# A change to a kernel

A Trainium2 kernel in raw Bass. Each change is traced through the code before it is run; then its result is given, and at the end why.

## The inputs

From the reference program:

~~~python
D_MODEL = 1024
BATCH = 1
SEQ = 512
DEPTH = 1
GRID_W = 64
CTX_LEN = 256
MIX_W = D_MODEL
NA_HEADS = 8
NA_HEAD_DIM = 64
NA_W = NA_HEADS * NA_HEAD_DIM
NA_KH = 8
NA_KW = 16
SGU_GROUPS = 8
SGU_W = MIX_W - NA_W
SGU_GROUP_DIM = SGU_W // SGU_GROUPS
SGU_CHUNK = 128
IN_COLS = 3 * NA_W + 2 * SGU_W
N_GROUPS = 4
EXPERTS_PER_GROUP = 4
N_EXPERTS = N_GROUPS * EXPERTS_PER_GROUP
TOP_K = 2
D_EXPERT = D_MODEL // 2
N_MOD = 6
EPS = 1e-6
DEPTH_2 = 2
D_MIX = D_MODEL
D_CONV = D_MIX // 4
D_LRU = D_MIX // 4
D_ATTN = D_MIX // 2
CONV_KERNEL = 31
LRU_HEADS = 4
LRU_HEAD_DIM = D_LRU // LRU_HEADS
LRU_CONV = 4
LRU_C = 8.0
HEAD_DIM = 64
N_Q_HEADS = D_ATTN // HEAD_DIM
N_KV_HEADS = 2
GQA_REP = N_Q_HEADS // N_KV_HEADS
KV_DIM = N_KV_HEADS * HEAD_DIM
WINDOW = 128
BLOCK = 128
REL_BUCKETS = 32
REL_MAX_DIST = 128
D_FF = 2816
ALPHA = (2.0 * DEPTH_2) ** 0.25
BETA = (8.0 * DEPTH_2) ** -0.25
LN_EPS = 1e-5
D_IN = 2 * D_CONV + 2 * D_LRU + D_ATTN + 2 * KV_DIM
def setup_inputs(seed=0):
    out = dict(first_inputs(seed))
    for name, value in second_inputs(seed + 1).items():
        if name != "x":
            out[name + "_2"] = value
    return out
def setup_inputs(seed=0):
    import zlib
    import numpy as np
    out = dict(_drawn_inputs(seed))
    spreads = {}
    factors = {'q_gain': 8.0,
     'k_gain': 8.0,
     'rpb': 8.0,
     'sgu_ln': 200.0,
     'sgu_b': 200.0,
     'out_gain': 16.587,
     'rg_b': 200.0,
     're_b': 200.0,
     'conv_dw_b_2': 8.0,
     'conv_ln_g_2': 3.138,
     'conv_ln_b_2': 8.0,
     'lru_conv_b_2': 3.857,
     'lru_ba_2': 64.0,
     'lru_bx_2': 31.638,
     'attn_sinks_2': 23.436,
     'rg_w': 2.889,
     're_w': 3.533,
     'w1': 2.746,
     'rel_bias_2': 2.782}
    for name, (base, spread) in spreads.items():
        noise = np.random.default_rng([zlib.crc32(name.encode()), seed]).standard_normal(out[name].shape)
        drawn = base * np.exp(spread * noise) if base else spread * noise
        out[name] = __import__('jax').numpy.asarray(drawn.astype(out[name].dtype))
    for name, factor in factors.items():
        out[name] = (out[name] * factor).astype(out[name].dtype)
    return out
~~~

## The kernel

This version passes the check below. Parts that the changes do not touch are left out, as marked.

~~~python
import concourse.bass as bass
from concourse import mybir
from contextlib import ExitStack
import numpy as np
import math
f32 = mybir.dt.float32
f32r = mybir.dt.float32r
ALU = mybir.AluOpType
ACT = mybir.ActivationFunctionType
AX = mybir.AxisListType
ds = bass.ds
P = 128
SEQ = 512
D = 1024
KC = D // P
TB = SEQ // P
HALF = 512
LAYERS = 2
D_FF = 2816
FC = D_FF // P
# ... lines 21 to 23 left out
N_DOWN = FC
# ... lines 25 to 29 left out
CONV_K = 31
LRU_K = 4
LRU_C = 8.0
QH = 8
BAND = 2 * P
NEG = -1e30
REL_BUCKETS = 32
REL_MAX_DIST = 128
DIST = 3 * P
# ... lines 39 to 45 left out
RP = 2 * GRID - 1
NDR = 15
# ... lines 48 to 52 left out
GROUPS, EPG, EXPERTS = 4, 4, 16
D_EXP = 512
MAX_BLOCKS = 23
# ... lines 56 to 60 left out
        self.at, self.pairs, self.slot = at, pairs, at % 2
# ... lines 62 to 67 left out
        self.nc, self.A, self.PS = nc, A, PS
        self.rows = nc.dram_tensor("dist_rows", [QH, P, DIST], f32, kind="Internal").ap()
# ... lines 70 to 72 left out
        self.loaded, self.widened, self.product, self.ready, self.stored = [sem("dist_" + n) for n in ("loaded", "widened", "product", "ready", "stored")]
# ... lines 74 to 94 left out
def shared(nc, ctx):
    S = Shared()
    sb = lambda n, shape, dt=f32: ctx.enter_context(nc.sbuf_tensor(n, shape, dt))
    sem = lambda n: ctx.enter_context(nc.semaphore(n))
    S.xtok = sb("xtok", [P, TB, D])
    S.xT_hi = sb("xT_hi", [P, KC, SEQ], f32r)
    S.xT_lo = sb("xT_lo", [P, KC, SEQ], f32r)
    S.raw = sb("w_raw", [P, 4, D])
    S.whi = sb("w_part_hi", [P, 2, D], f32r)
    S.wlo = sb("w_part_lo", [P, 2, D], f32r)
    S.ident = sb("identity", [P, P])
    S.PS = ctx.enter_context(nc.psum_tensor("PS", [P, 8, 512], f32))
    S.w_loaded = [sem("w_loaded0"), sem("w_loaded1")]
    S.w_hi, S.w_lo, S.w_used = sem("w_hi_ready"), sem("w_lo_ready"), sem("w_used")
    return S
def first_block(nc, ctx0, S, A, stop=None):
    xtok, xT_hi, xT_lo, raw, whi, wlo, ident, PS = S.xtok, S.xT_hi, S.xT_lo, S.raw, S.whi, S.wlo, S.ident, S.PS
    w_loaded, w_hi, w_lo, w_used = S.w_loaded, S.w_hi, S.w_lo, S.w_used
    ctx = ctx0.enter_context(ExitStack())
# ... lines 114 to 117 left out
    def sb(c, n, shape, dt=f32):
        return c.enter_context(nc.sbuf_tensor(n, shape, dt))
    def load_tile(sp, t, src):
        if t.plus(-1) > 0:
            sp.wait_ge(w_lo, t.plus(-1))
        sp.dma_start(raw[:, t.slot, :].rearrange("p (a n) -> p a n", n=src.shape[-1]), src).then_inc(w_loaded[t.slot], 16)
    def split_hi(t):
        nc.scalar.wait_ge(w_loaded[t.slot], t.loads())
        if t.plus(-1) > 0:
            nc.scalar.wait_ge(w_used, t.plus(-1))
        nc.scalar.activation(whi[:, t.slot, :], raw[:, t.slot, :], ACT.Copy).then_inc(w_hi, 1)
    def split_lo(t):
        nc.vector.wait_ge(w_hi, t.plus(1))
        nc.vector.tensor_tensor(wlo[:, t.slot, :], raw[:, t.slot, :], whi[:, t.slot, :].bitcast(f32), ALU.subtract).then_inc(w_lo, 1)
    def product(out, a, a_at, b, b_at, first, last):
        nc.tensor.matmul(out, a[0][a_at], b[0][b_at], start=first, stop=False)
        nc.tensor.matmul(out, a[0][a_at], b[1][b_at], start=False, stop=False)
        return nc.tensor.matmul(out, a[1][a_at], b[0][b_at], start=False, stop=last)
    W = (whi, wlo)
    XT = (xT_hi, xT_lo)
# ... lines 138 to 144 left out
    ys = nc.dram_tensor("expert_rows", [MAX_BLOCKS * P, D], f32, kind="Internal").ap()
    xs_rows = nc.dram_tensor("slot_rows", [(MAX_BLOCKS + 1) * P, D], f32, kind="Internal").ap()
# ... lines 147 to 187 left out
        def _(pool):
            nc.gpsimd.memset(sc4[:, :, 2:4], 0.0)
            nc.gpsimd.memset(eps6[:, :], EPS)
            pool.drain().then_inc(s_rps, 1)
        @block.scalar
        def _(act):
            def rows_out(n):
                act.wait_ge(a_used, KC * (n + 1) - WHOLE)
                nc.scalar.activation(five_rows[0:4, n, :], PS[0:4, rows_bank[n]:rows_bank[n] + 2, :].rearrange("p a n -> p (a n)"), ACT.Copy).then_inc(s_rows, 1)
# ... lines 197 to 292 left out
    hsum = sb(proj, "head_sums", [P, 3, TB * 8])
# ... lines 294 to 302 left out
        kc, of_ctx = i % KC, i // KC
# ... lines 304 to 307 left out
        src, b, s, (hi, _), full = chunk(i)
# ... lines 309 to 314 left out
        nc.scalar.activation(hi, src, ACT.Identity, bias=b, scale=s).then_inc(hi1, 1)
    def modulate_dve(dve, i):
        src, b, s, (hi, lo), full = chunk(i)
# ... lines 318 to 337 left out
        first = 4 * ((n // 4 + 1) % 2) + (2 if n >= 20 else 0)
# ... lines 339 to 582 left out
    S.distance_rows = DistanceRows(nc, raw, sem, A, PS)
# ... lines 584 to 597 left out
        half, kp = n // 4, MERGE_ROWS[n % 4]
# ... lines 599 to 805 left out
        def _(pool):
            nc.gpsimd.memset(sqb[:, 0:2, :], 0.0).then_inc(s_z2, 1)
            pool.wait_ge(s_z2, 1)
            pool.dma_start(xs_rows.rearrange("(j p) d -> p j d", p=P),
                           sqb[:, 0:2, :].rearrange("p a n -> p (a n)").unsqueeze(1).to_broadcast([P, MAX_BLOCKS + 1, D])).then_inc(s_xsz, 16)
            pool.wait_ge(s_xsz, 16)
        @block.sync
        def _(sp):
            for n in range(2, 8):
                w_out_tile(sp, n)
            for k, row in enumerate((1, 0)):
                sp.wait_ge(w_lo, N_WIN + 7 + k)
                sp.dma_start(raw[:, k, :], late_rows[row, :].partition_broadcast(P)).then_inc(s_late_in, 16)
            sp.wait_ge(s_late_in, 32)
# ... lines 820 to 894 left out
            def transposes(i):
                kc = MERGE_ORDER[i]
                src = ug if kc >= 4 else ona
                for b in range(TB):
                    to = PS[:, 4 + i % 4, b * P:(b + 1) * P] if kc >= 4 else PS[:, 4 + i % 4, :].rearrange("p (r b c) -> p b r c", b=TB, r=NB_ROWS)[:, b]
                    last = nc.tensor.transpose(to, src[:, b, (kc % 4) * P:(kc % 4 + 1) * P], ident[:, :])
                last.then_inc(tr5, 1)
# ... lines 902 to 930 left out
    moe = ExitStack()
    hf = sb(moe, "h_ffn", [P, TB, D])
    slots = sb(moe, "slots", [P, 2, TB])
    slot_i = sb(moe, "slot_index", [P, 2, TB], mybir.dt.int32)
    gates = sb(moe, "gates", [P, 2, TB])
    gf_row = sb(moe, "gf_row", [P, D])
    plan = sb(moe, "plan", [P, 32], mybir.dt.int32)
    RAW, PART, FIRST, NT = 12, 6, 8, 12
    raw_more = sb(moe, "expert_w_raw", [P, RAW - 4, D])
# ... lines 940 to 946 stand in the diff
    def load_down(sp, s, e, k):
        src = A["w2"][0, e, k * P:(k + 1) * P, :].rearrange("a (k p) n -> p (a k) n", p=P)
        sp.dma_start(e_raw(s).rearrange("p (a n) -> p a n", n=D), src).then_inc(e_ld[s % RAW], 16)
    xs_tok = sb(moe, "slot_tokens", [P, D])
# ... lines 951 to 957 stand in the diff
        sem("ex_" + n) for n in ("hi", "lo", "used", "rows_scattered", "rows_loaded", "rows_tr", "rows_hi", "rows_lo", "silu", "hid", "tr",
                                 "hT_hi", "hT_lo", "y", "store", "all_stored")]
    e_half, e_half_hi, e_half_lo = [sem("ex_first_half_" + n) for n in ("tr", "hi", "lo")]
    class At:
        def __init__(self, j, n, back=0, turns=None):
# ... lines 963 to 966 left out
            done = n + 1 if self.first else FIRST + n + 1
# ... lines 968 to 970 left out
    def tail(engine):
        near, last = [engine.value_load(plan[0:1, at:at + 1], min_val=EXPERTS - 2, max_val=MAX_BLOCKS) for at in (26, 25)]
        return lambda n: At(None, n, turns=near), lambda n: At(None, n, turns=last), last
    def wait_lo(engine, t):
        engine.wait_ge(e_lo, t.done)
    def expert_lo(t):
        nc.vector.wait_ge(e_hi, t.done)
        nc.vector.tensor_tensor(e_wlo(t.slot), e_raw(t.slot), e_whi(t.slot).bitcast(f32), ALU.subtract).then_inc(e_lo, 1)
    def scatter(i):
        k, b = i // TB, i % TB
        nc.gpsimd.indirect_dma_start(out=xs_rows[:, :], out_offset=bass.IndirectOffsetOnAxis(ap=slot_i[:, k, b:b + 1], axis=0), in_=hf[:, b, :], in_offset=None).then_inc(e_sc, 16)
# ... lines 982 to 989 left out
    lower = sb(rt, "before", [P, P])
# ... lines 991 to 1008 left out
    with nc.Block() as block:
        @block.sync
        def _(sp):
            for d, n in ((rw[:, :, :], "router_w"), (lower[:, :], "before"), (first4[:, :], "first4"), (jrow[:, :], "jrow")):
# ... lines 1013 to 1025 stand in the diff
            nc.gpsimd.memset(ones[:, :], 1.0)
            nc.gpsimd.memset(unit16[:, :], 1.0)
# ... lines 1028 to 1033 left out
        def _(act):
            def expert_hi(n):
                t = At(0, n)
                act.wait_ge(e_ld[t.slot % RAW], t.loads)
                nc.scalar.activation(e_whi(t.slot), e_raw(t.slot), ACT.Copy).then_inc(e_hi, 1)
            for kc in range(0, KC, 2):
                act.wait_ge(q_tr, kc + 1)
                nc.scalar.activation(hfT[:, kc, :], PS[:, kc, :], ACT.Copy).then_inc(q_ev, 1)
# ... lines 1042 to 1086 left out
        def _(dve):
# ... lines 1088 to 1204 left out
            TT(gates[:, 1, :], gates[:, 0, :], r1[:, 2, :], ALU.mult)
            for n in range(2, 4):
                expert_lo(At(0, n))
            dve.wait_ge(gf_loaded, 16)
# ... lines 1209 to 1427 stand in the diff
UP_HEAD = 4
TAIL = 8
FFN_TILES, FFN_USES = 66, 82
DOWN_SECOND = [0, 1, 2, 3, 6, 7, 4, 5]
# ... lines 1432 to 1434 left out
CUT = SEQ // 2
class Part:
    def __init__(self, n, hi, lo, used, free, first=0, turns=0):
        self.n, self.hi, self.lo = n, hi, lo
        self.made = n + 1 + 4 * turns
        self.room = n - 3 + 4 * turns
        self.loads = 16 * (n // 4 + 1) + 16 * turns
        self.used, self.first = used + 4 * turns, first
        self.free = free + 4 * turns if free else None
def second_block(nc, ctx, S, A, out):
    xtok, xT_hi, xT_lo, ident, PS = S.xtok, S.xT_hi, S.xT_lo, S.ident, S.PS
    whi, wlo = S.whi, S.wlo
    def sem(n):
        return ctx.enter_context(nc.semaphore(n))
    def sb(c, n, shape, dt=f32):
        return c.enter_context(nc.sbuf_tensor(n, shape, dt))
    flat = lambda t: t.rearrange("p a n -> p (a n)")
    raw = [S.raw[:, k, :] for k in range(4)]
    w_loaded = [sem(f"w2_loaded{k}") for k in range(4)]
    w_hi, w_lo, w_used = sem("w2_hi_ready"), sem("w2_lo_ready"), sem("w2_used")
    def load_tile(sp, t, src):
        if t.n >= 4:
            sp.wait_ge(w_lo, t.room)
        sp.dma_start(raw[t.n % 4].rearrange("p (a n) -> p a n", n=src.shape[-1]), src).then_inc(w_loaded[t.n % 4], 16)
    def split_hi(t):
        nc.scalar.wait_ge(w_loaded[t.n % 4], t.loads)
        if t.free is not None:
            nc.scalar.wait_ge(w_used, t.free)
        nc.scalar.activation(t.hi, raw[t.n % 4], ACT.Copy).then_inc(w_hi, 1)
    def split_lo(t):
        nc.vector.wait_ge(w_hi, t.made)
        nc.vector.tensor_tensor(t.lo, raw[t.n % 4], t.hi.bitcast(f32), ALU.subtract).then_inc(w_lo, 1)
    def product(out, a, a_at, b, b_at, first, last):
        nc.tensor.matmul(out, a[0][a_at], b[0][b_at], start=first, stop=False, skip_group_check=True)
        nc.tensor.matmul(out, a[0][a_at], b[1][b_at], start=False, stop=False, skip_group_check=True)
        return nc.tensor.matmul(out, a[1][a_at], b[0][b_at], start=False, stop=last, skip_group_check=True)
    XT = (xT_hi, xT_lo)
    ln_var, ln_rstd, ln_done = [sem("ln_" + n) for n in ("var_ready", "rstd_ready", "rows_normalised")]
    tr_done, xT_hi_ready, xT_ready = sem("rows_turned"), sem("xT_hi_ready"), sem("xT_ready")
    rows_loaded = sem("rows_loaded")
    FIRST = [0, 66, 88, 154, 220, 242]
# ... lines 1476 to 1483 left out
    def ffn_tile(s, k, h=None, tail=None, turns=0):
# ... lines 1485 to 1493 left out
        first, used = u + k + 9, u + 52 + N_DOWN + DOWN_SECOND.index(place) + 1
# ... lines 1495 to 1514 left out
    def up_src(l, j, g, i):
        w = (A["ffn_w_gate_2"], A["ffn_w_up_2"])[g]
        return w[l, j, :, ds(i * P, P)].rearrange("(k p) n -> p k n", p=P)
    def down_src(l, j, n):
        half, kp = n // (FC // 2), n % (FC // 2)
# ... lines 1520 to 1526 left out
        half, kp = n // 4, MOUT_ORDER[n % 4]
        return A["w_out_2"][l, kp * 2 * P:(kp + 1) * 2 * P, half * HALF:(half + 1) * HALF].rearrange("(k p) n -> p k n", p=P)
    class Unplaced:
        def __init__(self, n):
            self.n, self.room = n, n - 3
# ... lines 1532 to 1566 left out
    def ln_finish_dve(dve, s, half, rows_done=None):
# ... lines 1568 to 1580 left out
    def turned(half, kc):
        return PS[:, 4 + kc % 4, kc // 4 * CUT:(kc // 4 + 1) * CUT], slice(half * CUT, (half + 1) * CUT)
# ... lines 1583 to 1590 stand in the diff
            last.then_inc(tr_done, 1)
    def turn_act(act, s, half, kc):
        src, cols = turned(half, kc)
        n = (2 * s + half) * KC
        act.wait_ge(tr_done, n + min(2 * kc + 2, KC))
        if kc >= 4:
            act.wait_ge(xT_ready, n + kc - 3)
        nc.scalar.activation(xT_hi[:, kc, cols], src, ACT.Copy).then_inc(xT_hi_ready, 1)
    def turn_dve(dve, s, half, kc):
        src, cols = turned(half, kc)
        n = (2 * s + half) * KC
        dve.wait_ge(xT_hi_ready, n + kc + 1)
        nc.vector.tensor_tensor(xT_lo[:, kc, cols], src, xT_hi[:, kc, cols].bitcast(f32), ALU.subtract).then_inc(xT_ready, 1)
    F = {n: sem(f"ffn_{n}") for n in ("silu_done", "sum_done", "h_hi_ready", "h_ready")}
# ... lines 1605 to 1655 stand in the diff
    meanvar = sb(ctx, "ln_meanvar", [P, TB, 2])
    rstd = sb(ctx, "ln_rstd", [P, TB])
    eps = sb(ctx, "ln_eps", [P, 1])
    sinks = sb(ctx, "sinks", [P, QH])
    ones_ch = sb(ctx, "ones_channels", [P, P])
    def ffn(s):
# ... lines 1662 to 1664 left out
        with ExitStack() as c:
            h_hi = sb(c, f"h_hi{s}", [P, FC, SEQ], f32r)
            h_lo = sb(c, f"h_lo{s}", [P, FC, SEQ], f32r)
            silu = sb(c, f"silu{s}", [P, 2, SEQ])
            hsum = sb(c, f"hsum{s}", [P, 2, SEQ])
            H = (h_hi, h_lo)
# ... lines 1671 to 1676 stand in the diff
                    whole = q >= 2 * UP_HEAD
# ... lines 1678 to 1685 left out
                    self.done = q0 + q + 1 + 2 * turns
            with nc.Block() as block:
# ... lines 1688 to 1698 stand in the diff
                    with sp.Fori(0, (FC - UP_HEAD) // 2) as ii:
                        for k in range(4):
                            load_tile(sp, T(2 * UP_HEAD + k, ii), up_src(l, j, k % 2, ii * 2 + UP_HEAD + k // 2))
# ... lines 1702 to 1704 left out
                    if final:
                        rows = out[0].rearrange("(b p) d -> p b d", p=P)
                        for b in range(TB):
                            sp.wait_ge(rows_final, b + 1)
                            sp.dma_start(rows[:, b, :], xtok[:, b, :]).then_inc(stored, 16)
                        sp.wait_ge(stored, 16 * TB)
                @block.scalar
                def _(act):
                    def unit(w):
                        act.wait_ge(w_used, w.gate)
                        if w.q >= 2:
                            act.wait_ge(f["sum_done"], w.done - 2)
# ... lines 1717 to 1725 stand in the diff
                        ln_root_act(act, s - 1, 1)
                        split_hi(T(3))
                    unit(Unit(0))
# ... lines 1729 to 1759 left out
                def _(dve):
                    V = nc.vector
                    def unit(w):
                        dve.wait_ge(f["silu_done"], w.done)
                        dve.wait_ge(w_used, w.up)
# ... lines 1765 to 1773 stand in the diff
                        split_lo(T(3))
                        ln_finish_dve(dve, s - 1, 1)
                    unit(Unit(0))
# ... lines 1777 to 1819 left out
                def _(pe):
                    def unit(w, half=None):
                        for g, t in enumerate(w.tiles):
                            pe.wait_ge(w_lo, t.made)
                            if w.q >= 2:
                                pe.wait_ge(f["sum_done"], w.done - 2)
                            elif w.q == 1 and s:
                                pe.wait_ge(ln_var, 2 * s)
                            for kc in range(KC):
                                if half is not None and g == 0:
# ... lines 1830 to 1840 stand in the diff
                    unit(Unit(4), 1)
                    for q in range(5, 8):
                        unit(Unit(q))
# ... lines 1844 to 1846 left out
                    def down(n, blocks, last_of_second=False):
                        half, kp = n // (FC // 2), n % (FC // 2)
                        t = T(N_UP + n)
                        pe.wait_ge(w_lo, t.made)
# ... lines 1851 to 1857 left out
                        last.then_inc(w_used, 1)
# ... lines 1859 to 1862 left out
                    for n in range(N_DOWN - TAIL, N_DOWN):
                        down(n, (0, 1))
                    for at, place in enumerate(DOWN_SECOND):
# ... lines 1866 to 1871 stand in the diff
        "probs_out", "scores_read", "ptr_done", "pt_out0", "pt_out1", "tanh_out", "table_in", "gated_in", "q_lo", "v_turned", "diags", "glu_whole", "taps_done", "conv_ready", "mult_sq", "mult_out", "o_done", "o_out", "otr_done", "half0_read", "chain_a", "chain_b")}
    def mixer(s):
# ... lines 1874 to 1877 left out
        with ExitStack() as c:
# ... lines 1879 to 2170 left out
                def _(sp):
                    for n in range(4):
                        load_tile(sp, Unplaced(TO(0).n + n), mout_src(l, n))
                @block.gpsimd
                def _(pool):
                    nc.gpsimd.tensor_tensor(xc[:, :, :], xc[:, :, :], i_g[:, :, :], ALU.mult).then_inc(m["gated_in"], 1)
# ... lines 2177 to 2321 left out
            with nc.Block() as block:
                @block.sync
                def _(sp):
                    for n in range(4, N_MOUT):
                        load_tile(sp, TO(n), mout_src(l, n))
                    ahead.load(sp)
# ... lines 2328 to 2382 left out
                def _(pe):
# ... lines 2384 to 2387 left out
                    def out_rows(n, blocks, start, stop):
# ... lines 2389 to 2401 left out
                        last.then_inc(w_used, 1)
# ... lines 2403 to 2409 left out
                    transposes(pe, s + 1, 0)
# ... lines 2411 to 2417 stand in the diff
            ffn(s)
# ... lines 2419 to 2447 left out
    rows = np.full((8, NDR, RP + 1), NEG, np.float32)
    rows[:, :, GRID - KW:GRID + KW - 1] = g("rpb")[0]
    qr, qc, kr, kc = np.ogrid[0:NB_ROWS, 0:QCOLS, 0:NB_ROWS, 0:WCOLS]
# ... lines 2451 to 2465 left out
    rows = [g("conv_dw_w_2")] + [g(n)[:, None] for n in ("conv_dw_b_2", "conv_ln_g_2", "conv_ln_b_2")] + [g("lru_conv_w_2")] + [
        g(n)[:, None] for n in ("lru_conv_b_2", "lru_ba_2", "lru_bx_2", "lru_lambda_2")]
# ... lines 2468 to 2472 left out
        S = shared(nc, ctx)
# ... lines 2474 to 2486 left out
~~~

## The check

Each version is built for the chip and then run in the instruction-level simulator with its race detector on. The run must end, and the outputs must be finite and agree with the reference within bounds. A version can fail by a data race, a semaphore race, a deadlock, NaN or inf, wrong values, a read of memory that it has not written, or a refusal by the build. The simulator fills memory that was never written with NaN and refuses most reads of bytes that still belong to an earlier tile. The race detector takes semaphore waits and drains, with what follows from them, as order. Queue order serves between TensorE's matmuls and transposes, except in the row-tile case below; on another engine it does not order a compute instruction's write after an earlier compute instruction's read, whatever the distance. It also counts as data races, when nothing orders them, two engines on one PSUM bank and 32-partition quadrant, reads included; two matmuls from different row tiles of one tiling mode into one bank and quadrant; and two Pool instructions in which different Q7 cores both read or both write the same 16 partitions, the cores being counted from each operand's start partition. A wait on an engine's compute instruction covers its earlier compute instructions. Most reads of SBUF or PSUM bytes last written under another tensor's name are refused, padding included.

## Change 1, to the kernel above

~~~diff
--- before.py
+++ after.py
@@ -940,7 +940,9 @@
     e_ld = [sem(f"ex_loaded{k}") for k in range(RAW)]
     def e_raw(s):
         s %= RAW
-        return raw_more[:, s, :] if s < RAW - 4 else raw[:, (s - RAW + 6) % 4, :]
+        if 4 <= s < 8:
+            return raw[:, (s - 2) % 4, :]
+        return raw_more[:, s if s < 4 else s - 4, :]
     def load_up(sp, s, e, n):
         src = A["w1" if n < 4 else "w3"][0, e, n % 4 * 2 * P:(n % 4 + 1) * 2 * P, :].rearrange("a (p k) n -> p (a k) n", p=P)
         sp.dma_start(e_raw(s).rearrange("p (a n) -> p a n", n=D_EXP), src).then_inc(e_ld[s % RAW], 16)
@@ -951,7 +953,7 @@
     flat_hi, flat_lo = (t[:, :, :].rearrange("p k n -> p (k n)").rearrange("p (s n) -> p s n", n=D) for t in (xT_hi, xT_lo))
     def part(flat, more, s):
         s %= PART
-        return flat[:, s, :] if s < 4 else more[:, s - 4, :]
+        return more[:, s, :] if s < 2 else flat[:, s - 2, :]
     e_whi = lambda s: part(flat_hi, whi, s)
     e_wlo = lambda s: part(flat_lo, wlo, s)
     e_hi, e_lo, e_used, e_sc, e_xs, e_xt, e_xh, e_xl, e_sl, e_hd, e_tr, e_hh, e_hl, e_y, e_st, e_all = [
@@ -1013,13 +1015,13 @@
                 sp.dma_start(d, A[n]).then_inc(q_ld, 16)
             sp.dma_start(rbT[0:4, :], A["rg_b"][0].unsqueeze(1)).then_inc(q_ld, 16)
             sp.dma_start(rbT[4:20, :], A["re_b"][0].rearrange("g e -> (g e)").unsqueeze(1)).then_inc(q_ld, 16)
-            for n in range(FIRST):
+            for n in range(FIRST - 2):
                 load_up(sp, n, slice(0, 1), n)
-            for n in range(RAW - FIRST - 2):
+            for n in range(RAW - FIRST):
                 load_up(sp, FIRST + n, slice(1, 2), n)
             sp.wait_ge(q_n, TB)
-            for n in range(RAW - FIRST - 2, RAW - FIRST):
-                load_up(sp, FIRST + n, slice(1, 2), n)
+            for n in range(FIRST - 2, FIRST):
+                load_up(sp, n, slice(0, 1), n)
             sp.dma_start(gf_row[:, :], late_rows[2, :].partition_broadcast(P)).then_inc(gf_loaded, 16)
         @block.gpsimd
         def _(pool):
@@ -1209,219 +1211,220 @@
     rt.close()
     ex = ExitStack()
     KE = D_EXP // P
+    yb = sb(ex, "y_buf", [P, D])
     xs_hi = sb(ex, "rows_T_hi", [P, KC, P], f32r)
     xs_lo = sb(ex, "rows_T_lo", [P, KC, P], f32r)
     sl = sb(ex, "silu_e", [P, D_EXP])
     hid = sb(ex, "hidden_e", [P, D_EXP])
     hT_hi = sb(ex, "hidden_T_hi", [P, KE, P], f32r)
     hT_lo = sb(ex, "hidden_T_lo", [P, KE, P], f32r)
-    yb = sb(ex, "y_buf", [P, D])
     XS, HT = (xs_hi, xs_lo), (hT_hi, hT_lo)
-    with nc.Block() as block:
-        @block.sync
-        def _(sp):
-            def rows(j):
-                sp.dma_start(xs_tok[:, :], xs_rows[ds(j * P, P), :]).then_inc(e_xs, 16)
-            for n in range(RAW - FIRST, FIRST):
-                wait_lo(sp, At(0, n - RAW + FIRST))
-                load_up(sp, FIRST + n, slice(1, 2), n)
-            n_blocks = sp.value_load(plan[0:1, 24:25], min_val=EXPERTS, max_val=MAX_BLOCKS)
-            Near, Last, before_last = tail(sp)
-            sp.wait_ge(e_xt, 1)
-            sp.wait_ge(e_sc, 16 * 2 * TB)
-            rows(1)
+    def experts_sp(sp, first_tile):
+        def rows(j):
+            sp.dma_start(xs_tok[:, :], xs_rows[ds(j * P, P), :]).then_inc(e_xs, 16)
+        for n in range(RAW - FIRST, FIRST):
+            wait_lo(sp, At(0, n - RAW + FIRST))
+            load_up(sp, FIRST + n, slice(1, 2), n)
+        n_blocks = sp.value_load(plan[0:1, 24:25], min_val=EXPERTS, max_val=MAX_BLOCKS)
+        Near, Last, before_last = tail(sp)
+        sp.wait_ge(e_xt, 1)
+        sp.wait_ge(e_sc, 16 * 2 * TB)
+        rows(1)
+        for k in range(4):
+            wait_lo(sp, At(0, k + 4))
+            load_down(sp, FIRST + 8 + k, slice(0, 1), k)
+        with sp.Fori(2, n_blocks) as j:
+            e = sp.value_load(plan[0:1, ds(j, 1)], min_val=0, max_val=EXPERTS - 1)
+            for n in range(8):
+                wait_lo(sp, At(j, n, 1))
+                load_up(sp, FIRST + n, ds(e, 1), n)
+                if n == 3:
+                    sp.wait_ge(e_xt, j)
+                    rows(j)
+            e = sp.value_load(plan[0:1, ds(j - 1, 1)], min_val=0, max_val=EXPERTS - 1)
             for k in range(4):
-                wait_lo(sp, At(0, k + 4))
-                load_down(sp, FIRST + 8 + k, slice(0, 1), k)
-            with sp.Fori(2, n_blocks) as j:
-                e = sp.value_load(plan[0:1, ds(j, 1)], min_val=0, max_val=EXPERTS - 1)
-                for n in range(8):
-                    wait_lo(sp, At(j, n, 1))
-                    load_up(sp, FIRST + n, ds(e, 1), n)
-                    if n == 3:
-                        sp.wait_ge(e_xt, j)
-                        rows(j)
-                e = sp.value_load(plan[0:1, ds(j - 1, 1)], min_val=0, max_val=EXPERTS - 1)
-                for k in range(4):
-                    wait_lo(sp, At(j, 8 + k, 1))
-                    load_down(sp, FIRST + 8 + k, ds(e, 1), k)
-            sp.wait_ge(e_xt, n_blocks)
-            rows(n_blocks)
-            e = sp.value_load(plan[0:1, ds(n_blocks - 1, 1)], min_val=0, max_val=EXPERTS - 1)
-            for k in range(4):
-                wait_lo(sp, Near(k))
-                load_down(sp, FIRST + k, ds(e, 1), k)
-        @block.gpsimd
-        def _(pool):
-            for i in range(5, 2 * TB):
-                scatter(i)
-            pool.wait_ge(e_all, 1)
-        @block.tensor
-        def _(pe):
-            def rows_T(n, more):
-                if more:
-                    pe.wait_ge(e_xs, 16 * n - 16)
-                for kc in range(KC):
-                    if kc == KC // 2 and not more:
-                        last.then_inc(e_half, 1)
-                    last = nc.tensor.transpose(PS[:, kc // 4, (kc % 4) * P:(kc % 4 + 1) * P], xs_tok[:, kc // 2 * 2 * P:(kc // 2 + 1) * 2 * P].rearrange("t (p k) -> t k p", k=2)[:, kc % 2, :], ident[:, :])
-                last.then_inc(e_xt, 1)
-            def up(t):
-                n = t.n
-                wait_lo(pe, t)
-                for kk in range(2):
-                    kc = n % 4 * 2 + kk
-                    last = product(PS[:, 2 + n // 4, :], XS, (slice(None), kc), (e_whi(t.slot), e_wlo(t.slot)), (slice(None), slice(kk * D_EXP, (kk + 1) * D_EXP)), kc == 0, kc == KC - 1)
-                last.then_inc(e_used, 1)
-            def down(t, k):
-                wait_lo(pe, t)
-                for h in range(2):
-                    last = product(PS[:, 6 + h, :], HT, (slice(None), k), (e_whi(t.slot), e_wlo(t.slot)), (slice(None), slice(h * HALF, (h + 1) * HALF)), k == 0, k == KE - 1)
-                last.then_inc(e_used, 1)
-            def hidden_T(n):
-                for k in range(KE):
-                    last = nc.tensor.transpose(PS[:, 4, k * P:(k + 1) * P], hid[:, k * P:(k + 1) * P], ident[:, :])
-                last.then_inc(e_tr, 1)
-            rows_T(1, False)
-            n_blocks = pe.value_load(plan[0:1, 24:25], min_val=EXPERTS, max_val=MAX_BLOCKS)
-            Near, Last, before_last = tail(pe)
-            for n in range(FIRST):
-                if n in (0, 2):
-                    pe.wait_ge(*((e_half_lo, 1) if n == 0 else (e_xl, 1)))
-                up(At(0, n))
+                wait_lo(sp, At(j, 8 + k, 1))
+                load_down(sp, FIRST + 8 + k, ds(e, 1), k)
+        sp.wait_ge(e_xt, n_blocks)
+        rows(n_blocks)
+        e = sp.value_load(plan[0:1, ds(n_blocks - 1, 1)], min_val=0, max_val=EXPERTS - 1)
+        for k in range(4):
+            wait_lo(sp, Near(k))
+            load_down(sp, FIRST + k, ds(e, 1), k)
+        for k in range(4):
+            wait_lo(sp, Near(8 + k))
+            first_tile(k)
+    def experts_pool(pool):
+        for i in range(5, 2 * TB):
+            scatter(i)
+        pool.wait_ge(e_all, 1)
+    def experts_pe(pe):
+        def rows_T(n, more):
+            if more:
+                pe.wait_ge(e_xs, 16 * n - 16)
+            for kc in range(KC):
+                if kc == KC // 2 and not more:
+                    last.then_inc(e_half, 1)
+                last = nc.tensor.transpose(PS[:, kc // 4, (kc % 4) * P:(kc % 4 + 1) * P], xs_tok[:, kc // 2 * 2 * P:(kc // 2 + 1) * 2 * P].rearrange("t (p k) -> t k p", k=2)[:, kc % 2, :], ident[:, :])
+            last.then_inc(e_xt, 1)
+        def up(t):
+            n = t.n
+            wait_lo(pe, t)
+            for kk in range(2):
+                kc = n % 4 * 2 + kk
+                last = product(PS[:, 2 + n // 4, :], XS, (slice(None), kc), (e_whi(t.slot), e_wlo(t.slot)), (slice(None), slice(kk * D_EXP, (kk + 1) * D_EXP)), kc == 0, kc == KC - 1)
+            last.then_inc(e_used, 1)
+        def down(t, k):
+            wait_lo(pe, t)
+            for h in range(2):
+                last = product(PS[:, 6 + h, :], HT, (slice(None), k), (e_whi(t.slot), e_wlo(t.slot)), (slice(None), slice(h * HALF, (h + 1) * HALF)), k == 0, k == KE - 1)
+            last.then_inc(e_used, 1)
+        def hidden_T(n):
+            for k in range(KE):
+                last = nc.tensor.transpose(PS[:, 4, k * P:(k + 1) * P], hid[:, k * P:(k + 1) * P], ident[:, :])
+            last.then_inc(e_tr, 1)
+        rows_T(1, False)
+        n_blocks = pe.value_load(plan[0:1, 24:25], min_val=EXPERTS, max_val=MAX_BLOCKS)
+        Near, Last, before_last = tail(pe)
+        for n in range(FIRST):
+            if n in (0, 2):
+                pe.wait_ge(*((e_half_lo, 1) if n == 0 else (e_xl, 1)))
+            up(At(0, n))
+            if n == 5:
+                rows_T(2, True)
+        with pe.Fori(1, n_blocks) as j:
+            pe.wait_ge(e_hd, j + 1)
+            pe.wait_ge(e_xl, j + 1)
+            for n in range(8):
+                up(At(j, n))
+                if n == 0:
+                    hidden_T(j)
                 if n == 5:
-                    rows_T(2, True)
-            with pe.Fori(1, n_blocks) as j:
-                pe.wait_ge(e_hd, j + 1)
-                pe.wait_ge(e_xl, j + 1)
-                for n in range(8):
-                    up(At(j, n))
-                    if n == 0:
-                        hidden_T(j)
-                    if n == 5:
-                        rows_T(j + 2, True)
-                pe.wait_ge(e_hl, j)
-                pe.wait_ge(e_y, j)
-                for k in range(KE):
-                    down(At(j, 8 + k), k)
-            pe.wait_ge(e_hd, n_blocks + 1)
-            hidden_T(n_blocks)
-            pe.wait_ge(e_hl, n_blocks)
-            pe.wait_ge(e_y, n_blocks)
+                    rows_T(j + 2, True)
+            pe.wait_ge(e_hl, j)
+            pe.wait_ge(e_y, j)
             for k in range(KE):
-                down(Last(k), k)
-        @block.scalar
-        def _(act):
-            def send(n):
-                act.wait_ge(e_y, n + 1)
-                act.dma_start(ys[ds(n * P - P, P), :], yb[:, :]).then_inc(e_st, 16)
-            def hi(t):
-                act.wait_ge(e_ld[t.slot % RAW], t.loads)
-                if not (t.first and t.n < PART):
-                    act.wait_ge(e_used, t.free)
-                nc.scalar.activation(e_whi(t.slot), e_raw(t.slot), ACT.Copy).then_inc(e_hi, 1)
-            def rows_hi(n):
-                act.wait_ge(e_xt, n)
-                nc.scalar.activation(xs_hi[:, :, :].rearrange("p k n -> p (k n)"), PS[:, 0:2, :].rearrange("p a n -> p (a n)"), ACT.Copy).then_inc(e_xh, 1)
-            def hidden_hi(n):
-                act.wait_ge(e_tr, n)
-                nc.scalar.activation(hT_hi[:, :, :].rearrange("p k n -> p (k n)"), PS[:, 4, :], ACT.Copy).then_inc(e_hh, 1)
-            def silu(n, t):
-                act.wait_ge(e_used, t.done)
-                act.wait_ge(e_hd, n)
-                nc.scalar.activation(sl[:, :], PS[:, 2, :], ACT.Silu).then_inc(e_sl, 1)
-            for h in range(2):
-                act.wait_ge(*((e_half, 1) if h == 0 else (e_xt, 1)))
-                nc.scalar.activation(xs_hi[:, 4 * h:4 * h + 4, :].rearrange("p k n -> p (k n)"), PS[:, h, :], ACT.Copy).then_inc(e_xh if h else e_half_hi, 1)
-            n_blocks = act.value_load(plan[0:1, 24:25], min_val=EXPERTS, max_val=MAX_BLOCKS)
-            Near, Last, before_last = tail(act)
-            for n in range(PART, FIRST):
-                hi(At(0, n))
-            def turn(j, first):
-                hi(At(j, 0))
-                hi(At(j, 1))
-                if first:
-                    silu(1, At(0, 3))
-                    for n in range(2, 5):
-                        hi(At(j, n))
-                act.wait_ge(e_used, At(j, 7, 1).done)
-                rows_hi(j + 1)
-                for n in range(5 if first else 2, 7):
+                down(At(j, 8 + k), k)
+        pe.wait_ge(e_hd, n_blocks + 1)
+        hidden_T(n_blocks)
+        pe.wait_ge(e_hl, n_blocks)
+        pe.wait_ge(e_y, n_blocks)
+        for k in range(KE):
+            down(Last(k), k)
+    def experts_act(act, first_tiles):
+        def send(n):
+            act.wait_ge(e_y, n + 1)
+            act.dma_start(ys[ds(n * P - P, P), :], yb[:, :]).then_inc(e_st, 16)
+        def hi(t):
+            act.wait_ge(e_ld[t.slot % RAW], t.loads)
+            if not (t.first and t.n < PART):
+                act.wait_ge(e_used, t.free)
+            nc.scalar.activation(e_whi(t.slot), e_raw(t.slot), ACT.Copy).then_inc(e_hi, 1)
+        def rows_hi(n):
+            act.wait_ge(e_xt, n)
+            nc.scalar.activation(xs_hi[:, :, :].rearrange("p k n -> p (k n)"), PS[:, 0:2, :].rearrange("p a n -> p (a n)"), ACT.Copy).then_inc(e_xh, 1)
+        def hidden_hi(n):
+            act.wait_ge(e_tr, n)
+            nc.scalar.activation(hT_hi[:, :, :].rearrange("p k n -> p (k n)"), PS[:, 4, :], ACT.Copy).then_inc(e_hh, 1)
+        def silu(n, t):
+            act.wait_ge(e_used, t.done)
+            act.wait_ge(e_hd, n)
+            nc.scalar.activation(sl[:, :], PS[:, 2, :], ACT.Silu).then_inc(e_sl, 1)
+        for h in range(2):
+            act.wait_ge(*((e_half, 1) if h == 0 else (e_xt, 1)))
+            nc.scalar.activation(xs_hi[:, 4 * h:4 * h + 4, :].rearrange("p k n -> p (k n)"), PS[:, h, :], ACT.Copy).then_inc(e_xh if h else e_half_hi, 1)
+        n_blocks = act.value_load(plan[0:1, 24:25], min_val=EXPERTS, max_val=MAX_BLOCKS)
+        Near, Last, before_last = tail(act)
+        for n in range(PART, FIRST):
+            hi(At(0, n))
+        def turn(j, first):
+            hi(At(j, 0))
+            hi(At(j, 1))
+            if first:
+                silu(1, At(0, 3))
+                for n in range(2, 5):
                     hi(At(j, n))
-                hidden_hi(j)
-                for n in range(7, 10):
-                    hi(At(j, n))
-                if not first:
-                    send(j - 1)
-                silu(j + 1, At(j, 3))
-                hi(At(j, 10))
-                hi(At(j, 11))
-            turn(1, True)
-            with act.Fori(2, n_blocks) as j:
-                turn(j, False)
-            for k in range(4):
-                hi(Last(k))
-            hidden_hi(n_blocks)
-            send(before_last)
-            send(n_blocks)
-            act.wait_ge(e_st, 16 * n_blocks + 16)
-            act.sem_inc(e_all, 1)
-        @block.vector
-        def _(dve):
-            V = nc.vector
-            lo = expert_lo
-            def rows_lo(n):
-                dve.wait_ge(e_xh, n)
-                V.tensor_tensor(xs_lo[:, :, :].rearrange("p k n -> p (k n)"), PS[:, 0:2, :].rearrange("p a n -> p (a n)"), xs_hi[:, :, :].rearrange("p k n -> p (k n)").bitcast(f32), ALU.subtract).then_inc(e_xl, 1)
-            def hidden(n, t):
-                dve.wait_ge(e_sl, n)
-                dve.wait_ge(e_used, t.done)
-                V.tensor_tensor(hid[:, :], sl[:, :], PS[:, 3, :], ALU.mult).then_inc(e_hd, 1)
-            def hidden_lo(n):
-                dve.wait_ge(e_hh, n)
-                V.tensor_tensor(hT_lo[:, :, :].rearrange("p k n -> p (k n)"), PS[:, 4, :], hT_hi[:, :, :].rearrange("p k n -> p (k n)").bitcast(f32), ALU.subtract).then_inc(e_hl, 1)
-            def rows_out(n, done):
-                dve.wait_ge(e_used, done)
-                dve.wait_ge(e_st, 16 * n)
-                V.tensor_tensor(yb[:, :], PS[:, 6:8, :].rearrange("p a n -> p (a n)"), gf_row[:, :], ALU.mult).then_inc(e_y, 1)
-            V.sem_inc(e_st, 16)
-            V.sem_inc(e_y, 1)
-            V.sem_inc(e_hd, 1)
-            for h in range(2):
-                dve.wait_ge(*((e_half_hi, 1) if h == 0 else (e_xh, 1)))
-                V.tensor_tensor(xs_lo[:, 4 * h:4 * h + 4, :].rearrange("p k n -> p (k n)"), PS[:, h, :], xs_hi[:, 4 * h:4 * h + 4, :].rearrange("p k n -> p (k n)").bitcast(f32), ALU.subtract).then_inc(e_xl if h else e_half_lo, 1)
-            for n in range(4, FIRST):
-                lo(At(0, n))
-            n_blocks = dve.value_load(plan[0:1, 24:25], min_val=EXPERTS, max_val=MAX_BLOCKS)
-            Near, Last, before_last = tail(dve)
-            def turn(j, first):
-                for n in range(5 if first else 2):
-                    lo(At(j, n))
-                hidden(j, At(j, 7, 1))
-                rows_lo(j + 1)
-                for n in range(5 if first else 2, 7):
-                    lo(At(j, n))
-                hidden_lo(j)
-                if not first:
-                    rows_out(j - 1, At(j, 11, 1).done)
-                for n in range(7, 12):
-                    lo(At(j, n))
-            turn(1, True)
-            with dve.Fori(2, n_blocks) as j:
-                turn(j, False)
-            lo(Last(0))
-            lo(Last(1))
-            hidden(n_blocks, Near(7))
-            rows_out(before_last, Near(11).done)
-            hidden_lo(n_blocks)
-            lo(Last(2))
-            lo(Last(3))
-            rows_out(n_blocks, Last(3).done)
-    ex.close()
-    S.ys, S.slot_i, S.gates, S.y_rows = ys, slot_i, gates, raw_more
+            act.wait_ge(e_used, At(j, 7, 1).done)
+            rows_hi(j + 1)
+            for n in range(5 if first else 2, 7):
+                hi(At(j, n))
+            hidden_hi(j)
+            for n in range(7, 10):
+                hi(At(j, n))
+            if not first:
+                send(j - 1)
+            silu(j + 1, At(j, 3))
+            hi(At(j, 10))
+            hi(At(j, 11))
+        turn(1, True)
+        with act.Fori(2, n_blocks) as j:
+            turn(j, False)
+        for k in range(4):
+            hi(Last(k))
+        hidden_hi(n_blocks)
+        send(before_last)
+        act.wait_ge(e_used, Near(11).done)
+        first_tiles()
+        send(n_blocks)
+        act.wait_ge(e_st, 16 * n_blocks + 16)
+        act.sem_inc(e_all, 1)
+    def experts_dve(dve, first_tiles):
+        V = nc.vector
+        lo = expert_lo
+        def rows_lo(n):
+            dve.wait_ge(e_xh, n)
+            V.tensor_tensor(xs_lo[:, :, :].rearrange("p k n -> p (k n)"), PS[:, 0:2, :].rearrange("p a n -> p (a n)"), xs_hi[:, :, :].rearrange("p k n -> p (k n)").bitcast(f32), ALU.subtract).then_inc(e_xl, 1)
+        def hidden(n, t):
+            dve.wait_ge(e_sl, n)
+            dve.wait_ge(e_used, t.done)
+            V.tensor_tensor(hid[:, :], sl[:, :], PS[:, 3, :], ALU.mult).then_inc(e_hd, 1)
+        def hidden_lo(n):
+            dve.wait_ge(e_hh, n)
+            V.tensor_tensor(hT_lo[:, :, :].rearrange("p k n -> p (k n)"), PS[:, 4, :], hT_hi[:, :, :].rearrange("p k n -> p (k n)").bitcast(f32), ALU.subtract).then_inc(e_hl, 1)
+        def rows_out(n, done):
+            dve.wait_ge(e_used, done)
+            dve.wait_ge(e_st, 16 * n)
+            V.tensor_tensor(yb[:, :], PS[:, 6:8, :].rearrange("p a n -> p (a n)"), gf_row[:, :], ALU.mult).then_inc(e_y, 1)
+        V.sem_inc(e_st, 16)
+        V.sem_inc(e_y, 1)
+        V.sem_inc(e_hd, 1)
+        for h in range(2):
+            dve.wait_ge(*((e_half_hi, 1) if h == 0 else (e_xh, 1)))
+            V.tensor_tensor(xs_lo[:, 4 * h:4 * h + 4, :].rearrange("p k n -> p (k n)"), PS[:, h, :], xs_hi[:, 4 * h:4 * h + 4, :].rearrange("p k n -> p (k n)").bitcast(f32), ALU.subtract).then_inc(e_xl if h else e_half_lo, 1)
+        for n in range(4, FIRST):
+            lo(At(0, n))
+        n_blocks = dve.value_load(plan[0:1, 24:25], min_val=EXPERTS, max_val=MAX_BLOCKS)
+        Near, Last, before_last = tail(dve)
+        def turn(j, first):
+            for n in range(5 if first else 2):
+                lo(At(j, n))
+            hidden(j, At(j, 7, 1))
+            rows_lo(j + 1)
+            for n in range(5 if first else 2, 7):
+                lo(At(j, n))
+            hidden_lo(j)
+            if not first:
+                rows_out(j - 1, At(j, 11, 1).done)
+            for n in range(7, 12):
+                lo(At(j, n))
+        turn(1, True)
+        with dve.Fori(2, n_blocks) as j:
+            turn(j, False)
+        lo(Last(0))
+        lo(Last(1))
+        hidden(n_blocks, Near(7))
+        rows_out(before_last, Near(11).done)
+        hidden_lo(n_blocks)
+        lo(Last(2))
+        lo(Last(3))
+        dve.wait_ge(e_used, Near(11).done)
+        first_tiles()
+        rows_out(n_blocks, Last(3).done)
+    S.ys, S.slot_i, S.gates = ys, slot_i, gates
+    S.experts_sp, S.experts_pool, S.experts_pe, S.experts_act, S.experts_dve = experts_sp, experts_pool, experts_pe, experts_act, experts_dve
+    for memory in (ex, moe, ctx):
+        memory.close()
     def finish():
-        moe.close()
-        ctx.close()
         nc.clear_and_free_semaphores(own_sems)
         nc.all_engine_barrier()
     S.finish_first = finish
@@ -1583,8 +1586,8 @@
     def transposes(pe, s, half):
         if s:
             pe.wait_ge(ln_done, 2 * (s - 1) + half + 1)
-        elif half == 0:
-            pe.wait_ge(rows_in, 2)
+        else:
+            pe.wait_ge(rows_in, 2 * half + 2)
         for kc in (0, 4, 1, 5, 2, 6, 3, 7):
             for i in range(2):
                 last = nc.tensor.transpose(turned(half, kc)[0][:, i * P:(i + 1) * P], xtok[:, 2 * half + i, kc * P:(kc + 1) * P], ident[:, :])
@@ -1605,51 +1608,6 @@
     rows_final, stored = sem("rows_final"), sem("stored")
     y_in = [sem(f"y_rows{b}") for b in range(TB)]
     rows_in, consts_set = sem("rows_added"), sem("constants_set")
-    with nc.Block() as block:
-        @block.sync
-        def _(sp):
-            for k in range(4):
-                load_tile(sp, Unplaced(k), up_src(0, 0, k % 2, k // 2))
-        @block.gpsimd
-        def _(pool):
-            for b in range(TB):
-                for k in range(2):
-                    nc.gpsimd.indirect_dma_start(out=S.y_rows[:, 2 * b + k, :], out_offset=None, in_=S.ys[:, :], in_offset=bass.IndirectOffsetOnAxis(ap=S.slot_i[:, k, b:b + 1], axis=0)).then_inc(y_in[b], 16)
-        @block.scalar
-        def _(act):
-            for k in range(2):
-                split_hi(ffn_tile(0, k))
-            for kc in range(KC):
-                turn_act(act, 0, 0, kc)
-        @block.vector
-        def _(dve):
-            def added(b):
-                dve.wait_ge(y_in[b], 32)
-                for k in range(2):
-                    last = nc.vector.scalar_tensor_tensor(xtok[:, b, :], S.y_rows[:, 2 * b + k, :], S.gates[:, k, b:b + 1], xtok[:, b, :], ALU.mult, ALU.add)
-                    if k == 0:
-                        dve.drain()
-                last.then_inc(rows_in, 1)
-            for k in range(2):
-                split_lo(ffn_tile(0, k))
-            added(0)
-            added(1)
-            for kc in range(KC):
-                turn_dve(dve, 0, 0, kc)
-            added(2)
-            added(3)
-        @block.tensor
-        def _(pe):
-            transposes(pe, 0, 0)
-            for k in range(2):
-                t = ffn_tile(0, k)
-                pe.wait_ge(w_lo, t.made)
-                for kc in range(KC):
-                    if k == 0:
-                        pe.wait_ge(xT_ready, kc + 1)
-                    last = product(PS[:, k, 0:CUT], (t.hi, t.lo), (slice(None), slice(kc * P, (kc + 1) * P)), XT, (slice(None), kc, slice(0, CUT)), kc == 0, kc == KC - 1)
-                last.then_inc(w_used, 1)
-    S.finish_first()
     g_row = sb(ctx, "ln_g_row", [P, D])
     b_row = sb(ctx, "ln_b_row", [P, D])
     stats = sb(ctx, "ln_stats", [P, TB, 2, 6])
@@ -1671,6 +1629,8 @@
             tail_hi = sb(c, f"tail_hi{s}", [P, 2, D], f32r)
             tail_lo = sb(c, f"tail_lo{s}", [P, 2, D], f32r)
             T = lambda k, turns=0: ffn_tile(s, k, H, (tail_hi, tail_lo), turns)
+            y_rows = [flat(t).bitcast(f32) for t in (h_lo[:, FC - 4:FC - 2, :], h_lo[:, FC - 2:, :])] + [flat(silu[:, :, :]), flat(hsum[:, :, :])] + [
+                t[:, k, :].bitcast(f32) for t in (tail_hi, tail_lo) for k in range(2)]
             class Unit:
                 def __init__(self, q, turns=0):
                     self.q, self.turns = q, turns
@@ -1688,11 +1648,17 @@
                 @block.gpsimd
                 def _(pool):
                     if s == 0:
+                        S.experts_pool(pool)
+                        for b in range(TB):
+                            for k in range(2):
+                                nc.gpsimd.indirect_dma_start(out=y_rows[2 * b + k], out_offset=None, in_=S.ys[:, :], in_offset=bass.IndirectOffsetOnAxis(ap=S.slot_i[:, k, b:b + 1], axis=0)).then_inc(y_in[b], 16)
                         nc.gpsimd.memset(eps[:, :], LN_EPS)
                         nc.gpsimd.memset(ones_ch[:, :], 1.0 / 256.0)
                         pool.drain().then_inc(consts_set, 1)
                 @block.sync
                 def _(sp):
+                    if s == 0:
+                        S.experts_sp(sp, lambda k: load_tile(sp, Unplaced(k), up_src(0, 0, k % 2, k // 2)))
                     for k in range(4, 8):
                         load_tile(sp, T(k), up_src(l, j, k % 2, k // 2))
                     norm_rows(sp, s)
@@ -1717,9 +1683,13 @@
                         nc.scalar.activation(silu[:, w.two, 0:w.width], PS[:, 2 * w.two, 0:w.width], ACT.Silu).then_inc(f["silu_done"], 1)
                         act.wait_ge(f["sum_done"], w.done)
                         nc.scalar.activation(h_hi[:, ds(w.i, 1), w.cols], hsum[:, w.two:w.two + 1, 0:w.width], ACT.Copy).then_inc(f["h_hi_ready"], 1)
+                    def first_tiles():
+                        for k in range(4):
+                            split_hi(T(k))
                     if s == 0:
-                        split_hi(T(2))
-                        split_hi(T(3))
+                        S.experts_act(act, first_tiles)
+                        for kc in range(KC):
+                            turn_act(act, 0, 0, kc)
                         act.wait_ge(consts_set, 1)
                     else:
                         split_hi(T(2))
@@ -1765,9 +1735,26 @@
                         V.scalar_tensor_tensor(hsum[:, w.two, 0:w.width], silu[:, w.two, 0:w.width], 0.5, PS[:, 2 * w.two + 1, 0:w.width], ALU.mult, ALU.mult).then_inc(f["sum_done"], 1)
                         dve.wait_ge(f["h_hi_ready"], w.done)
                         V.tensor_tensor(h_lo[:, ds(w.i, 1), w.cols], hsum[:, w.two:w.two + 1, 0:w.width], h_hi[:, ds(w.i, 1), w.cols].bitcast(f32), ALU.subtract).then_inc(f["h_ready"], 1)
+                    def first_tiles():
+                        for k in range(2):
+                            split_lo(T(k))
+                    def added(b):
+                        dve.wait_ge(y_in[b], 32)
+                        for k in range(2):
+                            last = V.scalar_tensor_tensor(xtok[:, b, :], y_rows[2 * b + k], S.gates[:, k, b:b + 1], xtok[:, b, :], ALU.mult, ALU.add)
+                            if k == 0:
+                                dve.drain()
+                        last.then_inc(rows_in, 1)
                     if s == 0:
+                        S.experts_dve(dve, first_tiles)
                         split_lo(T(2))
                         split_lo(T(3))
+                        added(0)
+                        added(1)
+                        for kc in range(KC):
+                            turn_dve(dve, 0, 0, kc)
+                        added(2)
+                        added(3)
                     else:
                         ln_sums_dve(dve, 1)
                         split_lo(T(2))
@@ -1830,11 +1817,11 @@
                                     pe.wait_ge(xT_ready, (2 * s + half) * KC + kc + 1)
                                 last = product(PS[:, 2 * w.two + g, 0:w.width], (t.hi, t.lo), (slice(None), slice(kc * P, (kc + 1) * P)), XT, (slice(None), kc, w.cols), kc == 0, kc == KC - 1)
                             last.then_inc(w_used, 1)
-                    if s:
-                        unit(Unit(0), 0)
+                    if s == 0:
+                        S.experts_pe(pe)
+                        transposes(pe, 0, 0)
+                    unit(Unit(0), 0)
                     unit(Unit(1))
-                    if s == 0:
-                        pe.wait_ge(xT_ready, KC)
                     transposes(pe, s, 1)
                     unit(Unit(2))
                     unit(Unit(3))
@@ -1866,6 +1853,8 @@
                         if at == 4 and not final:
                             transposes(pe, s + 1, 0)
                         down(N_DOWN - TAIL + place, (2, 3), at == TAIL - 1)
+    ffn(0)
+    S.finish_first()
     M = {n: sem(f"mix_{n}") for n in (
         "pads_set", "small_loaded", "gates_loaded", "gates_done", "gates_out", "scan_out",
         "mean_done", "sq_done", "var_done", "std_out", "norm_out", "silu_out", "evac", "y_hi", "y_ready", "scores_done", "max_out", "rows_mixed", "taps_read", "vt_out",
@@ -2411,7 +2400,7 @@
                     for n in (4, 5):
                         out_rows(n, (2, 3), None, 5)
             room.close()
-    for s in range(6):
+    for s in range(1, 6):
         if s in MIXERS:
             mixer(s)
         else:
~~~

### Trace

1. The diff, in order.
- `e_raw`: slots 4 to 7 go to `raw`, the others to `raw_more`. `part`: slots 0 and 1 go to `whi`/`wlo`, 2 to 5 to `xT_hi`/`xT_lo`.
- Router block: tiles 0..5 and 8..11 load early, 6 and 7 after `q_n`.
- `yb` is allocated before `xs_hi`. The expert block becomes five functions; `first_tile`/`first_tiles` calls are inserted; `ex`, `moe`, `ctx` close before the functions run.
- `transposes`: half 1 of s = 0 now waits `rows_in >= 4`.
- The block that gathered `ys`, added rows and started the FFN is removed; its work moves into `ffn(0)`.
- `y_rows` become views of `h_lo`, `silu`, `hsum`, `tail_hi`, `tail_lo`.
- `ffn(0)` and `S.finish_first()` are called before the mixer's semaphores; the loop starts at 1.

2. New `e_raw`, by hand with RAW = 12. `raw[:, (s - 2) % 4, :]` gives slot 4 → raw[2], 5 → raw[3], 6 → raw[0], 7 → raw[1]. Slots 0..3 → raw_more[0..3] and 8..11 → raw_more[4..7]; `raw_more` has RAW - 4 = 8 rows, so the indices fit and none repeat.

3. Router loads. Tiles 0..5 include slots 4 and 5 (raw[2], raw[3]); tiles 6 and 7 (raw[0], raw[1]) come after `sp.wait_ge(q_n, TB)`. The old code put its slots 10 and 11 on raw[0] and raw[1] after the same wait, and `late_rows` is what sits in those two. The same two rows stay protected; this closes.

4. New `part`, PART = 6. Stream index of turn tile n is 8 + n plus a multiple of 12, so its part slot is (8 + n) % 6. `Last(0..3)` give 2, 3, 4, 5, all in `xT`. `Near(10)` and `Near(11)` give 0 and 1, in `whi`/`wlo`. Does `first_tiles` overwrite a part still read? Both ScalarE and VectorE first do `wait_ge(e_used, Near(11).done)`, so TensorE has finished with both `whi`/`wlo` slots. Closed for those slots. Where T(2) and T(3) are placed is in left-out lines.

5. What is in `raw` when SP reaches the new loop? In the steady loop `load_down(sp, FIRST + 8 + k, ...)` uses s = 16 + k, and 16 + k mod 12 = 4 + k. For the last turn run, that is the tile `Near(8 + k)`:
- Near(8): slot 4, raw[2].
- Near(9): slot 5, raw[3].
- Near(10): slot 6, raw[0].
- Near(11): slot 7, raw[1].
The pairing of `Near` with that turn follows from `wait_lo(sp, Near(k))` before `load_down(sp, FIRST + k, ...)`, which refills the slot that turn tile k vacates.

6. The new SP lines: `for k in range(4): wait_lo(sp, Near(8 + k)); first_tile(k)`, with `first_tile(k)` being `load_tile(sp, Unplaced(k), ...)`. In the second block's `load_tile`, `t.n >= 4` is false for k = 0..3, so no further wait is issued, and the destination is `raw[t.n % 4]`, that is `S.raw[:, k, :]`.
- k = 0: waits for the lo of Near(8), writes raw[0], which holds Near(10).
- k = 1: waits for Near(9), writes raw[1], which holds Near(11).
- k = 2: waits for Near(10), writes raw[2], which held Near(8).
- k = 3: waits for Near(11), writes raw[3], which held Near(9).
The wait is rotated by two against the row. The first two trips are not covered by their own wait.

7. Could something else order Near(10)'s readers before the k = 0 DMA? The readers are ScalarE's `hi(At(j, 10))` and VectorE's `lo` of the same tile. VectorE runs `for n in range(7, 12): lo(...)`, so the `e_lo` value awaited for Near(8) is reached before the lo of tiles 9, 10 and 11. On ScalarE, `hi` of tiles 7, 8, 9 precedes `send`, `silu(j + 1, ...)` and only then `hi(At(j, 10))`; Near(8)'s lo needs only `hi` of tile 8. SP's earlier waits, `e_xt >= n_blocks` and Near(0..3), concern rows_T in the last turn after up tile 5 and early tiles; neither implies hi of tile 10. Near(8)'s lo is the newest fact SP holds about these engines. No printed wait orders the write after those reads.

8. Is the earlier DMA into raw[0] at least ordered before the new one? Near(10)'s own load completes into `e_ld[6]`, which only ScalarE's `hi` of tile 10 awaits. The Trainium skill page on DMA states that two DMAs through one engine or queue are not ordered, so SP's issue order does not serve. The same holds for raw[1] with Near(11). Both the write-write pair and the read-write pair are open.

9. Deadlock check. VectorE's `first_tiles` waits `w_hi`; ScalarE raises it before `send(n_blocks)`; it needs `w_loaded`, which SP supplies after Near(11)'s lo, already issued in the turn. `Last(k)`'s loads precede on SP. `e_all` follows `send(n_blocks)`, which follows VectorE's last `rows_out`. No cycle appears in printed lines.

10. The gather. Pool issues it after `e_all`, raised after `e_st` shows all `ys` stores complete. `added(b)` waits `y_in[b] >= 32`, both gathers in full. The drain stands between its two accumulations. `turn_act` into `xT_hi` follows `tr_done`, which follows `rows_in`, so the last down parts are past. These close.

11. Closed stacks. `raw_more`, `gates`, `slot_i` and others are used after release while `h_hi`, `h_lo`, `tail_*` may take their bytes. `S.gates` is read in `added` after gathers write `y_rows`. Addresses depend on left-out allocations, so nothing is settled there. raw belongs to `S` throughout, so step 6 involves one tensor and one name.

12. Weighing. The rotated wait of step 6 is fixed by printed lines and independent of data or schedule: the load into raw[0] has no order against the conversion of Near(10), and likewise raw[1] against Near(11). Wrong weights would also follow, but the race detector meets the unordered pair as it happens. Layout overlaps remain merely possible. The forecast is a data race on `w_raw`.

Verdict before the run: it fails with a data race (chance of passing: 4 in 100).

### Result

The version failed with a data race.

~~~text
RaceCondition: Single-core race (core 0)
WRITE(w_raw) without proper synchronization with prior op READ(w_raw) which is DVE instruction #762, but this WRITE is only synchronized with DVE instructions through #760. The current op is SDMA packets on HWDGE queue of SP (qSPDynamicHW) engines 0,1,2,3,4,5,6,7,8,9,10,11,12,13,14,15 (#328 on engine 0).
Prior Instruction I-4495 : DVE TensorTensor wait:S[ex_hi]>=R[DVE_tmp_4492] out=[dt.float32r@w_part_lo_set:[[2048, 128], [1, 1024]]] in=[dt.float32@w_raw_set:[[4096, 128], [1, 1024]], dt.float32@w_part_hi_set:[[2048, 128], [1, 1024]]] op=AluOpType.subtract  update:S[ex_lo]++1
Current Instruction I-3722 :  SP DMACopy wait:S[ex_lo]>=R[SP_tmp_3719] out=[dt.float32@w_raw_set:[[4096, 128], [128, 8], [1, 128]]] in=[dt.float32@in_ffn_w_gate_2_set:[[2816, 128], [360448, 8], [1, 128]]] queue=qSPDynamicHW mode=Copy oob_is_err=True cce_op=AluOpType.bypass single_packet=False ant_dge_precooked=True  update:S[w2_loaded0]+=16
~~~

## Trying a fix

Step 6 already found this. The message is its k = 0 trip: the `w2_loaded0` DMA into raw[0] is ordered through DVE #760, Near(8)'s conversion, while #762, Near(10)'s, still reads that row. k = 1 repeats the slip with Near(11). Each wait must name its row's tile.

~~~diff
--- before.py
+++ after.py
@@ -1253,5 +1253,5 @@
             load_down(sp, FIRST + k, ds(e, 1), k)
         for k in range(4):
-            wait_lo(sp, Near(8 + k))
+            wait_lo(sp, Near(8 + (k + 2) % 4))
             first_tile(k)
     def experts_pool(pool):
~~~

The trips now wait for Near(10), Near(11), Near(8) and Near(9), the tiles in raw[0] to raw[3]. Each `e_lo` wait follows the tile's load and its ScalarE read as well. VectorE reaches these counts without the new tiles, so no deadlock comes. The remaining risk is what the early stop hid: the closed stacks, with new tiles and gathered rows over expert tensors whose addresses rest on left-out lines. Chance of passing: 77 in 100.

The patched version passed the check.

The pass confirms that the rotated wait was the fault and that the released memory feared in the forecast raises no objection in the check; the patched version was not run on a chip. The patch cures the fault and keeps the change. The sentence "Each wait must name its row's tile" above is stricter than the rule: the k = 2 and k = 3 trips of change 1 waited for Near(10) and Near(11), and those waits already covered the earlier conversions of Near(8) and Near(9). Only the first two trips had to change. The printed code shows no other place to mend.

## Why change 1 failed

The rule is the race detector's: a DMA that overwrites a buffer must be ordered, by semaphore waits or drains and what follows from them, after the compute instructions' earlier reads and writes of those bytes. Before the change these loads stood in a later `nc.Block()`, and for k below 4 `load_tile` issued no wait, so the boundary between the blocks protected them. A chip can be harmed too: the Trainium skill's architecture page calls unsynchronised concurrent access to the same memory a real hazard, and expert weights could be replaced before conversion (not run).

The trace in hindsight. The forecast before the run was right, and steps 5 to 7 decided it.

Step 7 is false in one aside: `e_xt >= n_blocks` does not "concern rows_T in the last turn". TensorE's last turn is j = n_blocks - 1, whose `rows_T(j + 2)` brings `e_xt` to n_blocks + 1; n_blocks is reached at j = n_blocks - 2. The conclusion stands.

Step 12's "Wrong weights would also follow" is too strong: they follow only if the load lands before the conversion (not run).

Steps 4 and 11 left the placement of T(2) and T(3) and the reuse of released memory to left-out lines. The patched version keeps both, so the check accepts them.

To carry over. When a buffer's slot-to-row map is rotated and another phase starts refilling the rows by its own index, compute for each refill which old tile occupies that row, and check that some wait before it covers that tile's last read, whether it names that tile or a later one.
